# A change to a kernel

A Trainium2 kernel in raw Bass. Each change is traced through the code before it is run; then its result is given, and at the end why.

## The inputs

From the reference program:

~~~python
D_MODEL = 1024
BATCH = 1
SEQ = 256
DEPTH = 2
GRID_W = 64
CTX_LEN = 256
FNET_GROUPS = 4
FNET_GROUP_DIM = 128
FNET_WIDTH = FNET_GROUPS * FNET_GROUP_DIM
NA_HEADS = 8
NA_HEAD_DIM = 64
NA_WIDTH = NA_HEADS * NA_HEAD_DIM
NA_KH = 8
NA_KW = 16
NA_SCALE = NA_HEAD_DIM ** -0.5
MLA_HEADS = 8
MLA_Q_LORA = 256
MLA_KV_LORA = 128
MLA_NOPE_DIM = 64
MLA_ROPE_DIM = 32
MLA_V_DIM = 64
MLA_WIDTH = MLA_HEADS * MLA_V_DIM
MLA_SCALE = (MLA_NOPE_DIM + MLA_ROPE_DIM) ** -0.5
ATTN_BLOCK = 128
ROPE_BASE = 10000.0
N_BRANCH = 3
BRANCH_DIM = 512
FFN_HIDDEN = -(-8 * D_MODEL // (3 * 256)) * 256
NORM_EPS = 1e-5
DEEPNORM_ALPHA = (2 * DEPTH) ** 0.25
DEEPNORM_BETA = (8 * DEPTH) ** -0.25
IN_SIZES = (FNET_WIDTH, NA_WIDTH, NA_WIDTH, NA_WIDTH, MLA_Q_LORA, MLA_KV_LORA, MLA_ROPE_DIM, N_BRANCH * D_MODEL)
IN_DIM = int(sum(IN_SIZES))
IN_OFFSETS = [int(v) for v in np.cumsum(IN_SIZES)[:-1]]
N_MIXERS = 2
N_LAYERS_A = (DEPTH + N_MIXERS - 1) // N_MIXERS
LRU_WIDTH = D_MODEL
def setup_inputs(seed=0):
    out = dict(first_inputs(seed))
    for name, value in second_inputs(seed + 1).items():
        if name != "x":
            out[name + "_2"] = value
    return out
def setup_inputs(seed=0):
    import zlib
    import numpy as np
    out = dict(_drawn_inputs(seed))
    spreads = {}
    factors = {'c_ctx': 3.597,
     'b_mod': 3.173,
     'mla_q_norm_g': 8.0,
     'mla_kv_norm_g': 8.0,
     'w_qr': 4.685,
     'na_rpb': 8.0,
     'norm_mix_g_2': 3.459,
     'lru_b_y_2': 8.0,
     'lru_b_in_2': 6.433,
     'lru_conv_b_2': 5.9,
     'lru_b_a_2': 8.0,
     'lru_b_x_2': 8.0,
     'lru_b_out_2': 22.759,
     'norm_ffn_g_2': 3.703,
     'pool_scale_2': 4.201}
    for name, (base, spread) in spreads.items():
        noise = np.random.default_rng([zlib.crc32(name.encode()), seed]).standard_normal(out[name].shape)
        drawn = base * np.exp(spread * noise) if base else spread * noise
        out[name] = jnp.asarray(drawn.astype(out[name].dtype))
    for name, factor in factors.items():
        out[name] = (out[name] * factor).astype(out[name].dtype)
    return out
~~~

## The kernel

This version passes the check below. Parts that the changes do not touch are left out, as marked.

~~~python
from contextlib import ExitStack
import numpy as np
import concourse.bass as bass
from concourse import mybir
F32 = mybir.dt.float32
F32R = mybir.dt.float32r
ALU = mybir.AluOpType
ACT = mybir.ActivationFunctionType
AX = mybir.AxisListType
P = 128
D = 1024
KT = D // P
SEQ = 256
CTX = 256
TOK = SEQ + CTX
# ... lines 16 to 72 left out
        at = C_DFT + 256 + half * SEQ
# ... lines 74 to 82 left out
class Quiet:
# ... lines 84 to 88 left out
class Counts:
    def __init__(self, eng, sems, own, dry=False):
        self.eng, self.sems, self.names, self.dry = eng, sems, own, dry
        self.start = {n: 0 for n in sems}
        self.count = {n: 0 for n in own}
        self.turn, self.stride = None, {}
        self.bank = {}
    def s(self, name):
        return self.start[name]
    def value(self, name, value):
        if self.turn is not None and self.stride.get(name):
            assert value > 0, (name, value)
            return self.turn * self.stride[name] + value
        assert value > 0 or self.dry, (name, value)
        return value
    def at(self, name, further=0):
        return self.value(name, self.start[name] + further)
    def own(self, name):
        return self.value(name, self.count[name])
    def up(self, name, by=1):
        assert name in self.names, name
        self.count[name] += by
        return self.sems[name]
# ... lines 112 to 118 stand in the diff
    "dve": ["weight_low", "dve_read", "side_summed", "side_flipped", "side_added", "dve_done", "centred", "input_low", "one_minus_a2", "scanned",
            "max_done", "probs_ready", "branch_low", "keys_copied", "hidden_low", "var_done",
            "rotary_copied", "rotated_done", "lambda_done", "bias_done", "latent_normed", "copied_out"],
# ... lines 122 to 128 stand in the diff
    offset = [16512]
    def sb(name, shape, dt=F32, at=None):
        size = 4
        for s in shape[1:]:
            size *= s
        if at is None:
            at = offset[0]
# ... lines 136 to 142 left out
        def at(shift):
            return [both[:, j * n + shift:(j + 1) * n + shift].rearrange("p (k t) -> p k t", k=rows) for j in range(2)]
# ... lines 145 to 150 left out
    SIDE = sb("SIDE", [P, KT, 512])
# ... lines 152 to 156 left out
    CC = sb("CC", [P, KT, 32])
    CON = sb("CON", [P, C_KEEP])
    ONES = sb("ONES", [P, P])
    MODROW = sb("MODROW", [P, 512])
    DER = sb("DER", [P, 12, KT])
# ... lines 162 to 164 left out
    def reg(name, at, shape, dt=F32):
        return sb(name, shape, dt, at=REG + 4 * at)
# ... lines 167 to 193 left out
    SQR = reg("SQR", 11264, [P, 2, TOK])
    MU = reg("MU", 11776, [P, TOK])
    RSTD = reg("RSTD", 12288, [P, TOK])
# ... lines 197 to 213 left out
    PS = [stack.enter_context(nc.psum_tensor(f"ps{b}", [P, 512], F32)) for b in range(8)]
    sem = {n: stack.enter_context(nc.semaphore(n)) for names in OWN.values() for n in names}
# ... lines 216 to 220 left out
    W96 = SIDE[:, 0:3, :].rearrange("p a b -> p (a b)").rearrange("p (k h c) -> p k h c", k=2, h=HEADS)
    WUK = SIDE[:, 3, :]
    WUV = SIDE[:, 4, :]
# ... lines 224 to 240 left out
    def gather_flipped(e):
        blocks = MODROW[:, :].rearrange("p (q a r) -> p q a r", q=4, a=4)
# ... lines 243 to 246 left out
    class Side:
        flip_at = 3
        def __init__(self, mat, chunk, per_turn=0):
            self.mat, self.chunk, self.per_turn = mat, chunk, per_turn
        def at(self, K):
            return self.chunk if not self.per_turn or K.turn is None else K.turn * self.per_turn + self.chunk
        def sp(self, e, K, j):
            if K.s("side_rows") + j:
# ... lines 255 to 260 stand in the diff
                e.wait_ge(sem["values_done"], K.at("values_done"))
            src = rows(wmod[self.mat])
            c = self.at(K)
# ... lines 264 to 269 stand in the diff
            if K.s("side_added") + j:
                e.wait_ge(sem["side_added"], K.at("side_added", j))
            for b in (4, 5):
                reader, count = K.bank[b]
                e.wait_ge(sem[reader], K.value(reader, count))
            for k in range(KT):
                g = k % 4
                ins = e.matmul(PS[4][32 * g:32 * g + 32, :], CC[:, k, :], SIDE[:, k, :], start=k < 4, stop=k >= 4)
            ins.then_inc(K.up("side_rows"), 1)
        def flip(self, e, K, j):
            e.wait_ge(sem["side_rows"], K.at("side_rows", j + 1))
            e.transpose(MODROW[:, :], PS[4][:, :]).then_inc(K.up("side_flipped"), 1)
        def pe_turn(self, e, K, j):
            e.wait_ge(sem["side_flipped"], K.at("side_flipped", j + 1))
            gather_flipped(e).then_inc(K.up("side_turned"), 1)
            for b in (4, 5):
                K.bank[b] = ("side_added", K.s("side_added") + j + 1)
        def dve(self, e, K, j):
            e.wait_ge(sem["side_turned"], K.at("side_turned", j + 1))
# ... lines 289 to 291 left out
            dyn = K.turn is not None and self.per_turn
            dst = MODT[:, self.mat, bass.ds(4 * c, 4), :] if dyn else MODT[:, self.mat, 4 * c:4 * c + 4, :]
            bias = VEC[:, t, bass.ds(4 * c + (r + first), 4)] if dyn else VEC[:, t, r + first + 4 * c:r + first + 4 * c + 4]
            ps = PS[5][:, 0:12].rearrange("p (q v) -> p q v", v=3)
            e.tensor_tensor(dst, ps, bias.unsqueeze(2).to_broadcast([P, 4, 3]), ALU.add) \
                .then_inc(K.up("side_added"), 1)
    class SideOnDve(Side):
        flip_at = 2
# ... lines 300 to 306 stand in the diff
            for k in self.parts.get(m, ()):
                v = CC[:, k, self.v:self.v + 1]
                if k == 0:
                    e.wait_ge(sem["side_loaded"], K.at("side_loaded", 16))
                    e.tensor_scalar(MODROW[:, :], SIDE[:, k, :], v, None, ALU.mult).then_inc(K.up("dve_done"), 1)
                    continue
                e.wait_ge(sem["dve_done"], K.own("dve_done"))
                last = k == KT - 1
                e.scalar_tensor_tensor(out=MODROW[:, :], in0=SIDE[:, k, :], scalar=v, in1=MODROW[:, :], op0=ALU.mult,
                                       op1=ALU.add).then_inc(K.up("side_summed" if last else "dve_done"), 1)
        def flip(self, e, K, j):
            e.wait_ge(sem["side_summed"], K.own("side_summed"))
            e.transpose(VAR[:, :], MODROW[:, :]).then_inc(K.up("dve_done"), 1)
            e.wait_ge(sem["dve_done"], K.own("dve_done"))
            e.tensor_reduce(SIDESUM[:, :], VAR[:, :].rearrange("p (b i) -> p b i", i=32), AX.X, ALU.add) \
                .then_inc(K.up("side_flipped"), 1)
        def pe_turn(self, e, K, j):
            reader, count = K.bank[5]
            e.wait_ge(sem[reader], K.value(reader, count))
            e.wait_ge(sem["side_flipped"], K.at("side_flipped", j + 1))
            blocks = SIDESUM[:, :].rearrange("p (q a) -> p q a", a=4)
            for a in range(4):
                ins = e.matmul(PS[5][32 * a:32 * a + 32, 0:4], CON[:, C_SEL:C_SEL + 32], blocks[:, :, a],
                               start=True, stop=True)
            ins.then_inc(K.up("side_turned"), 1)
            K.bank[5] = ("side_added", K.s("side_added") + j + 1)
        def dve(self, e, K, j):
            e.wait_ge(sem["side_turned"], K.at("side_turned", j + 1))
            c = self.at(K)
            name, first = bmod[self.mat]
            t, r = place[name]
            dyn = K.turn is not None and self.per_turn
            dst = MODT[:, self.mat, bass.ds(4 * c, 4), self.v] if dyn else MODT[:, self.mat, 4 * c:4 * c + 4, self.v]
            bias = VEC[:, t, bass.ds(4 * c + (r + first), 4)] if dyn else VEC[:, t, r + first + 4 * c:r + first + 4 * c + 4]
            e.tensor_tensor(dst, PS[5][:, 0:4], bias, ALU.add).then_inc(K.up("side_added"), 1)
    class Unit:
# ... lines 343 to 345 left out
        func = ACT.Copy
# ... lines 347 to 382 left out
        def split_act(self, e, K, m, loads):
# ... lines 384 to 386 left out
            e.activation(SH[:, m, 0:kt, :], RAW[p][:, 0:kt, o:o + P], ACT.Copy).then_inc(K.up("weight_high"), 1)
        def split_dve(self, e, K, m):
            p = m // 2
            e.wait_ge(sem["weight_high"], K.at("weight_high", m + 1))
# ... lines 391 to 402 left out
        def pe(self, e, K):
# ... lines 404 to 406 left out
            for m, k in self.order():
                if self.side and (m, k) == (3, 0) and not self.by_k:
                    self.side.pe_rows(e, K, 0)
# ... lines 410 to 414 left out
                if k == 0:
                    e.wait_ge(sem["weight_low"], K.at("weight_low", m - 3))
                    reader, count = K.bank[self.bank0 + m]
                    e.wait_ge(sem[reader], K.value(reader, count))
# ... lines 419 to 426 left out
                if k == self.kt - 1:
                    ins.then_inc(K.up("products"), 1)
            if self.side:
                self.side.pe_turn(e, K, 0)
            fa, fd = K.s("act_read"), K.s("dve_read")
            for m in range(4):
                if self.read[m] == "a":
                    fa += 1
                    K.bank[self.bank0 + m] = ("act_read", fa)
# ... lines 436 to 442 left out
        def freed(self, m):
            return 4 if self.hold else m + 1
        def act(self, e, K):
            for m in range(4):
                if self.mid and m == 2:
                    self.mid.act(e, K)
                e.wait_ge(sem["products"], K.at("products", self.freed(m)))
# ... lines 450 to 455 stand in the diff
            for m in range(4):
                if self.side and m == 0 and (self.by_k or self.hold):
                    self.side.flip(e, K, 0)
                if self.side and m == self.side.flip_at and not (self.by_k or self.hold):
                    self.side.flip(e, K, 0)
                if self.mid and m >= 2:
                    (self.mid.dve_spread if m == 2 else self.mid.dve_scale)(e, K)
                e.wait_ge(sem["products"], K.at("products", m + 1))
                self.read_dve(e, K, m)
                if m == 3 and self.side:
                    self.side.dve(e, K, 0)
                if self.nxt:
                    self.nxt.split_dve(e, K, m)
# ... lines 469 to 479 stand in the diff
            unit.loaded = True
        def sp(self, e, K):
            self.unit.load(e, K)
        def pe(self, e, K):
            pass
        pool = pe
        def act(self, e, K):
# ... lines 487 to 491 left out
    class Columns(Unit):
# ... lines 493 to 497 left out
    class Copied(Columns):
        read = "aaaa"
        def read_act(self, e, K, m):
            c0, c1 = self.wide(m)
            e.activation(self.dst(m), PS[m][:, 0:c1 - c0], self.func, scale=self.scale).then_inc(K.up("act_read"), 1)
    class Features(Copied):
# ... lines 504 to 506 left out
    class Compressed(Copied):
        def wide(self, m):
            return self.tokens if m < 2 else (0, TOK)
    class Gelu(Copied):
        def read_act(self, e, K, m):
            i = self.tile0 + m
            e.activation(GB[:, i, :], PS[self.bank0 + m][:, 0:SEQ], ACT.Gelu_apprx_tanh, bias=vec("lru_b_y_2", i)) \
                .then_inc(K.up("act_read"), 1)
    class GeluLru(Gelu):
        def split_next(self, e, K, tiles):
            for m in tiles:
                e.wait_ge(sem["products"], K.at("products", m + 1))
                self.nxt.split_act(e, K, m, 2)
        def act(self, e, K):
# ... lines 521 to 524 left out
            for k in range(KT):
                e.wait_ge(sem["one_minus_a2"], K.at("one_minus_a2", 4 * (k // 4) + 4))
                e.activation(LT[:, k, :], LT[:, k, :], ACT.Sqrt).then_inc(K.up("root_done"), 1)
# ... lines 528 to 530 left out
        def pool(self, e, K):
            for k in range(KT):
                e.wait_ge(sem["act_read"], K.at("act_read", k - 7))
                e.tensor_tensor(GI[:, k, :], GI[:, k, :], XC[:, k, :], ALU.mult).then_inc(K.up("gated_done"), 1)
        def scan(self, e, K, half):
            t = slice(4 * half, 4 * half + 4)
            e.wait_ge(sem["root_done"], K.at("root_done", 4 * half + 4))
            e.wait_ge(sem["gated_done"], K.at("gated_done", 4 * half + 4))
            e.tensor_tensor(GI[:, t, :], GI[:, t, :], LT[:, t, :], ALU.mult).then_inc(K.up("dve_done"), 1)
            e.wait_ge(sem["dve_done"], K.own("dve_done"))
# ... lines 541 to 547 left out
                e.tensor_tensor(XR[:, t, 0:SEQ], LA[:, t, :], LA[:, t, :], ALU.mult).then_inc(K.up("dve_done"), 1)
                e.wait_ge(sem["dve_done"], K.own("dve_done"))
# ... lines 550 to 557 left out
    class Values(Columns):
        read = "aaaa"
        hold = True
        def pe(self, e, K):
            for t in range(4):
                if t == 2 and self.side:
                    self.side.pe_rows(e, K, 0)
                reader, count = K.bank[t]
                e.wait_ge(sem[reader], K.value(reader, count))
# ... lines 567 to 576 left out
                ins.then_inc(K.up("products"), 1)
# ... lines 578 to 580 left out
        def act(self, e, K):
            for m in range(4):
                e.wait_ge(sem["products"], K.at("products", m + 1))
# ... lines 584 to 586 left out
        def read_act(self, e, K, m):
            e.activation(NV[:, m, :], PS[m][:, :], ACT.Copy).then_inc(K.up("act_read"), 1)
    class Branch(Columns):
        kt = 4
        read = "dddd"
        def read_dve(self, e, K, m):
# ... lines 593 to 595 left out
            e.wait_ge(sem["act_read"], K.at("act_read", -4 + m + 1))
# ... lines 597 to 602 left out
            e.tensor_tensor(acc, acc, tmp, ALU.add).then_inc(K.up("dve_done"), 1)
            e.wait_ge(sem["dve_done"], K.own("dve_done"))
            if self.b == 2:
                high, low = H_IN[self.layer]
                e.tensor_copy(high[:, i, c0:c1], acc).then_inc(K.up("dve_done"), 1)
                e.wait_ge(sem["dve_done"], K.own("dve_done"))
                e.tensor_tensor(low[:, i, c0:c1], acc, high[:, i, c0:c1].bitcast(F32), ALU.subtract) \
                    .then_inc(K.up("hidden_low"), 1)
    def stats_pool(e, K, first, tokens, mean):
        c0, c1 = tokens
        def total(t):
            e.wait_ge(sem["dve_read"], K.at("dve_read", t % 4 + 1))
            so_far = X[:, 0, c0:c1]
            if t > 1:
                e.wait_ge(sem["pool_done"], K.own("pool_done"))
                so_far = S1[:, c0:c1]
            e.tensor_tensor(S1[:, c0:c1], so_far, X[:, t, c0:c1], ALU.add).then_inc(K.up("pool_done"), 1)
        def add_square(t):
            e.wait_ge(sem["tile_squared"], K.at("tile_squared", t + 1 if first else t - 2))
            if t > 1:
                e.wait_ge(sem["square_added"], K.own("square_added"))
            e.tensor_tensor(S2[:, c0:c1], S2[:, c0:c1], SQR[:, t % 2, c0:c1], ALU.add).then_inc(K.up("square_added"), 1)
# ... lines 625 to 630 left out
    class Residual(Columns):
        read = "dddd"
        stats = True
        def read_dve(self, e, K, m):
            i = self.tile0 + m
            c0, c1 = self.tokens
            if self.folded and m == 0:
                e.wait_ge(sem["pool_done"], K.at("pool_done"))
# ... lines 639 to 642 left out
        def dve(self, e, K):
            if self.first and self.stats and K.turn is not None:
                e.wait_ge(sem["pool_done"], K.at("pool_done"))
# ... lines 646 to 649 left out
        def pool(self, e, K):
            if self.stats:
                stats_pool(e, K, self.first, self.tokens, self.mean)
        def read_act(self, e, K, m):
# ... lines 654 to 658 left out
            if t >= 3:
                e.wait_ge(sem["square_added"], K.at("square_added", t - 4))
            elif t == 0 and K.s("square_added"):
                e.wait_ge(sem["square_added"], K.at("square_added"))
            to = S2[:, c0:c1] if t == 0 else SQR[:, t % 2, c0:c1]
            e.activation(to, X[:, t, c0:c1], ACT.Square).then_inc(K.up("tile_squared"), 1)
    class UpGated(Columns):
# ... lines 666 to 671 left out
        def read_act(self, e, K, m):
            if m < 2:
                c0, c1 = self.tokens
                e.wait_ge(sem["dve_read"], K.at("dve_read", m - 1))
                e.activation(SG[:, m, c0:c1], PS[m][:, 0:c1 - c0], ACT.Silu).then_inc(K.up("act_read"), 1)
        def read_dve(self, e, K, m):
# ... lines 678 to 682 left out
            e.wait_ge(sem["act_read"], K.at("act_read", j + 1))
# ... lines 684 to 686 left out
            e.tensor_copy(high[:, h, c0:c1], HT[:, j, c0:c1]).then_inc(K.up("dve_done"), 1)
            e.wait_ge(sem["dve_done"], K.own("dve_done"))
# ... lines 689 to 691 left out
    class UpSquared(Columns):
        read = "dddd"
        tokens = (0, SEQ)
        def read_act(self, e, K, m):
            e.activation(SG4[:, m, :], PS[m][:, 0:SEQ], ACT.Relu).then_inc(K.up("act_read"), 1)
        def read_dve(self, e, K, m):
            h = self.h0 + m
            e.wait_ge(sem["act_read"], K.at("act_read", m + 1))
# ... lines 700 to 704 left out
            e.tensor_copy(high[:, h, 0:SEQ], ht).then_inc(K.up("dve_done"), 1)
            e.wait_ge(sem["dve_done"], K.own("dve_done"))
# ... lines 707 to 717 left out
    class Norm:
# ... lines 719 to 728 left out
        def pe(self, e, K):
# ... lines 730 to 733 left out
            if self.stats:
                c0, c1 = self.tokens
                reader, count = K.bank[6]
                e.wait_ge(sem[reader], K.value(reader, count))
# ... lines 738 to 741 left out
        def pe_sums(self, e, K):
            c0, c1 = self.tokens
            if K.s("square_added"):
                e.wait_ge(sem["square_added"], K.at("square_added"))
                e.wait_ge(sem["pool_done"], K.at("pool_done"))
            else:
                e.wait_ge(sem["dve_done"], K.at("dve_done"))
            for b in (6, 7):
                reader, count = K.bank[b]
                e.wait_ge(sem[reader], K.value(reader, count))
# ... lines 752 to 768 left out
        def dve_spread(self, e, K):
# ... lines 770 to 776 left out
            if self.mean:
                e.tensor_scalar(MU[:, c0:c1], PS[6][:, 0:n], 1.0 / D, None, ALU.mult).then_inc(K.up("dve_done"), 1)
                e.wait_ge(sem["dve_done"], K.own("dve_done"))
                e.tensor_tensor(var, MU[:, c0:c1], MU[:, c0:c1], ALU.mult).then_inc(K.up("dve_done"), 1)
                e.wait_ge(sem["dve_done"], K.own("dve_done"))
                e.scalar_tensor_tensor(out=var, in0=PS[7][:, 0:n], scalar=1.0 / D, in1=var, op0=ALU.mult,
                                       op1=ALU.subtract).then_inc(K.up("dve_done"), 1)
                e.wait_ge(sem["dve_done"], K.own("dve_done"))
                e.tensor_scalar(var, var, 0.0, self.eps, ALU.max, ALU.add).then_inc(K.up("var_done"), 1)
            else:
                sums = PS[6 if self.summed else 7]
                e.tensor_scalar(var, sums[:, 0:n], 1.0 / D, self.eps, ALU.mult, ALU.add).then_inc(K.up("var_done"), 1)
# ... lines 789 to 792 left out
            e.wait_ge(sem["root_done"], K.at("root_done", 1))
            e.reciprocal(RSTD[:, c0:c1], var).then_inc(K.up("dve_done"), 1)
        def dve(self, e, K):
# ... lines 796 to 800 left out
            e.wait_ge(sem["dve_done"], K.own("dve_done"))
            high, low = A_IN[self.home]
            def centre(k):
# ... lines 804 to 807 left out
                if self.mean:
                    if k >= 2 or self.split:
                        e.tensor_tensor(t, X[:, k, c0:c1], MU[:, c0:c1], ALU.subtract).then_inc(K.up("dve_done"), 1)
                        e.wait_ge(sem["dve_done"], K.own("dve_done"))
                    e.tensor_tensor(t, t, RSTD[:, c0:c1], ALU.mult).then_inc(K.up("centred"), 1)
                else:
                    e.tensor_tensor(t, X[:, k, c0:c1], RSTD[:, c0:c1], ALU.mult).then_inc(K.up("centred"), 1)
# ... lines 815 to 819 left out
                    e.wait_ge(sem["modulated"], K.at("modulated", k + 1))
                    a = A32[:, k % 2, c0:c1]
                    e.tensor_copy(high[:, k, c0:c1], a).then_inc(K.up("dve_done"), 1)
                    e.wait_ge(sem["dve_done"], K.own("dve_done"))
# ... lines 824 to 846 left out
                    e.wait_ge(sem["x_normed"], K.own("x_normed"))
# ... lines 848 to 853 left out
                        e.wait_ge(sem["x_normed"], K.own("x_normed"))
# ... lines 855 to 863 left out
        def pool(self, e, K):
            pass
# ... lines 866 to 913 left out
    class Fourier:
# ... lines 915 to 920 left out
        def pe(self, e, K):
            e.wait_ge(sem["act_read"], K.at("act_read", -4))
            e.wait_ge(sem["constants_loaded"], K.at("constants_loaded"))
            for b in (4, 5, 6, 7):
                reader, count = K.bank[b]
# ... lines 926 to 980 left out
            e.wait_ge(sem["act_read"], K.at("act_read"))
# ... lines 982 to 986 left out
    class Attention:
# ... lines 988 to 1011 left out
        def pe(self, e, K):
            V = NV if self.kind == "na" else MV
            e.wait_ge(sem["act_read"], K.at("act_read"))
# ... lines 1015 to 1019 left out
            def free(b):
                reader, count = K.bank[b]
# ... lines 1022 to 1076 left out
        def act(self, e, K):
# ... lines 1078 to 1095 left out
            def out(pair):
                t, tok, ps = self.outputs(pair)
# ... lines 1098 to 1107 left out
        def dve(self, e, K):
# ... lines 1109 to 1117 left out
                    e.wait_ge(sem["dve_done"], K.own("dve_done"))
# ... lines 1119 to 1124 left out
                e.wait_ge(sem["dve_done"], K.own("dve_done"))
                pr = PR[:, n % 2, 0:c1 - c0]
                e.tensor_scalar(pr, pr, rinv, None, ALU.mult).then_inc(K.up("probs_ready"), 1)
            def out(pair):
                t, tok, ps = self.outputs(pair)
# ... lines 1130 to 1147 left out
            e.wait_ge(sem["act_read"], K.own("act_read"))
# ... lines 1149 to 1151 left out
    class LatentNorm:
        def __init__(self, layer, nq):
            self.layer, self.nq = layer, nq
        def pe(self, e, K):
            nq = self.nq
            for b in (5, 6, 7):
                reader, count = K.bank[b]
# ... lines 1159 to 1180 left out
            e.tensor_tensor(KEYROPE[64:96, :], PS[5][64:96, 0:SEQ], SIN, ALU.mult).then_inc(K.up("dve_done"), 1)
            e.tensor_tensor(KR[64:96, 0:SEQ], KR[64:96, 0:SEQ], COS, ALU.mult).then_inc(K.up("dve_done"), 1)
            e.wait_ge(sem["dve_done"], K.own("dve_done"))
# ... lines 1184 to 1187 left out
            e.wait_ge(sem["root_done"], K.at("root_done", 2))
            e.reciprocal(RT[:, 0, 0:nq], RT[:, 0, 0:nq]).then_inc(K.up("dve_done"), 1)
            e.wait_ge(sem["dve_done"], K.own("dve_done"))
# ... lines 1191 to 1195 left out
            e.wait_ge(sem["dve_done"], K.own("dve_done"))
            e.scalar_tensor_tensor(out=CKV[:, :], in0=CKV[:, :], scalar=vec("mla_kv_norm_g", l), in1=RT[:, 1, :],
                                   op0=ALU.mult, op1=ALU.mult).then_inc(K.up("latent_normed"), 1)
    class Latent:
# ... lines 1200 to 1204 left out
        def pe(self, e, K):
            nq = self.nq
            for b in (4, 5, 6, 7):
                reader, count = K.bank[b]
# ... lines 1209 to 1211 left out
            def rotate(j):
                if j < 2:
                    reader, count = K.bank[j]
# ... lines 1215 to 1259 left out
                e.tensor_tensor(t, rotated, sin, ALU.mult).then_inc(K.up("dve_done"), 1)
                e.tensor_tensor(q, q, cos, ALU.mult).then_inc(K.up("dve_done"), 1)
                e.wait_ge(sem["dve_done"], K.own("dve_done"))
# ... lines 1263 to 1272 left out
    class Start:
# ... lines 1274 to 1283 left out
            e.wait_ge(sem["dve_done"], K.at("dve_done", 1))
# ... lines 1285 to 1287 left out
            e.wait_ge(sem["dve_done"], K.at("dve_done", 1))
# ... lines 1289 to 1292 left out
                    e.wait_ge(sem["dve_done"], K.at("dve_done", 4 + 2 * k - 3))
# ... lines 1294 to 1297 left out
        def dve(self, e, K):
# ... lines 1299 to 1302 left out
            def add(k):
                if k:
                    e.wait_ge(sem["dve_done"], K.own("dve_done"))
                e.wait_ge(sem["dve_read"], K.at("dve_read", k + 1))
                if k:
                    e.tensor_tensor(S1[:, :], S1[:, :], X[:, k, :], ALU.add).then_inc(K.up("dve_done"), 1)
                else:
                    e.tensor_copy(S1[:, :], X[:, k, :]).then_inc(K.up("dve_done"), 1)
                e.wait_ge(sem["act_done"], K.at("act_done", k + 1))
                square = NT[:, k % 2, :]
                if k:
                    e.tensor_tensor(S2[:, :], S2[:, :], square, ALU.add).then_inc(K.up("dve_done"), 1)
                else:
                    e.tensor_copy(S2[:, :], square).then_inc(K.up("dve_done"), 1)
# ... lines 1317 to 1341 left out
        def pool(self, e, K):
            pass
    class EarlySides:
# ... lines 1345 to 1358 left out
                e.wait_ge(sem["side_turned"], K.at("side_turned", j + 1))
# ... lines 1360 to 1362 left out
        def pe(self, e, K):
            e.wait_ge(sem["silu_done"], K.at("silu_done"))
            for b in range(4, 7):
                reader, count = K.bank[b]
# ... lines 1367 to 1377 left out
            for j in range(4):
# ... lines 1379 to 1381 left out
                if j:
                    e.wait_ge(sem["side_added"], K.at("side_added", j))
                gather_flipped(e).then_inc(K.up("side_turned"), 1)
# ... lines 1385 to 1387 left out
        def pool(self, e, K):
            pass
    DIMS = {1: "a -> a", 2: "a b -> (a b)", 3: "a b c -> (a b c)"}
    class LruOut:
# ... lines 1392 to 1397 left out
        def pool(self, e, K):
            for j, k in enumerate(self.tiles):
                e.wait_ge(sem["scanned"], K.at("scanned", k - 7))
                e.wait_ge(sem["act_read"], K.at("act_read", j - 3))
                e.tensor_tensor(XC[:, k, :], XC[:, k, :], GB[:, k, :], ALU.mult).then_inc(K.up("gated_done"), 1)
        def dve(self, e, K):
            e.wait_ge(sem["products"], K.at("products", -self.products))
            for j, k in enumerate(self.tiles):
                e.wait_ge(sem["gated_done"], K.at("gated_done", j + 1))
                e.tensor_copy(Y8H[:, k, :], XC[:, k, :]).then_inc(K.up("dve_done"), 1)
                e.wait_ge(sem["dve_done"], K.own("dve_done"))
                e.tensor_tensor(Y8L[:, k, :], XC[:, k, :], Y8H[:, k, :].bitcast(F32), ALU.subtract) \
                    .then_inc(K.up("hidden_low"), 1)
    class LruBias:
# ... lines 1412 to 1414 left out
        def pool(self, e, K):
            e.wait_ge(sem["centred"], K.at("centred"))
            e.wait_ge(sem["side_added"], K.at("side_added"))
            e.tensor_tensor(DER[:, 8, :], vec("lru_b_out_2", 0, 8), mod(2, 2, 2), ALU.mult).then_inc(K.up("pool_done"), 1)
            e.wait_ge(sem["pool_done"], K.own("pool_done"))
            for k in range(KT):
                e.tensor_scalar(X[:, k, 0:SEQ], X[:, k, 0:SEQ], DER[:, 8, k:k + 1], None, ALU.add) \
                    .then_inc(K.up("pool_done"), 1)
    class Conv(Copied):
# ... lines 1424 to 1427 left out
        def read_act(self, e, K, m):
            i = self.tile0 + m
            e.activation(XR[:, i, 3:3 + SEQ], PS[m][:, 0:SEQ], ACT.Identity, bias=vec("lru_b_in_2", i)) \
                .then_inc(K.up("act_read"), 1)
            if i == 0:
                e.wait_ge(sem["dve_done"], K.at("dve_done", 1))
            e.wait_ge(sem["act_read"], K.own("act_read"))
            e.activation(XC[:, i, :], XR[:, i, 0:SEQ], ACT.Identity, bias=vec("lru_conv_b_2", i),
                         scale=vec("lru_conv_w_2", i)).then_inc(K.up("tap_done"), 1)
        def read_dve(self, e, K, m):
# ... lines 1438 to 1440 left out
            for t in range(1, 4):
                e.scalar_tensor_tensor(out=xc, in0=XR[:, i, t:t + SEQ], scalar=vec("lru_conv_w_2", 8 * t + i),
                                       in1=xc, op0=ALU.mult, op1=ALU.add).then_inc(K.up("dve_done"), 1)
                e.wait_ge(sem["dve_done"], K.own("dve_done"))
            e.tensor_copy(Y8H[:, i, :], xc).then_inc(K.up("dve_done"), 1)
            e.wait_ge(sem["dve_done"], K.own("dve_done"))
            e.tensor_tensor(Y8L[:, i, :], xc, Y8H[:, i, :].bitcast(F32), ALU.subtract).then_inc(K.up("hidden_low"), 1)
    class Gates(Columns):
# ... lines 1449 to 1451 left out
        def pe(self, e, K):
            for p in range(2):
                for i in range(KT):
# ... lines 1455 to 1457 left out
                    if p == 0:
                        reader, count = K.bank[i]
                        e.wait_ge(sem[reader], K.value(reader, count))
                    else:
                        e.wait_ge(sem["act_read"], K.at("act_read", i + 1))
# ... lines 1463 to 1470 left out
                    ins.then_inc(K.up("products"), 1)
            for i in range(KT):
                K.bank[i] = ("act_read", K.s("act_read") + KT + i + 1)
        def act(self, e, K):
            for p in range(2):
                for i in range(KT):
                    e.wait_ge(sem["products"], K.at("products", KT * p + i + 1))
                    e.activation((GI if p else LA)[:, i, :], PS[i][:, 0:SEQ], ACT.Sigmoid,
                                 bias=vec("lru_b_x_2" if p else "lru_b_a_2", i)).then_inc(K.up("act_read"), 1)
                for m in range(2):
                    self.nxt.split_act(e, K, 2 * p + m, 2)
                if p == 0:
                    e.wait_ge(sem["lambda_done"], K.at("lambda_done"))
                    e.wait_ge(sem["act_read"], K.own("act_read"))
                    for k in range(KT):
                        e.activation(LT[:, k, :], LA[:, k, :], ACT.Tanh, scale=DER[:, 7, k:k + 1]) \
                            .then_inc(K.up("act_done"), 1)
            e.wait_ge(sem["act_done"], K.own("act_done"))
# ... lines 1489 to 1491 left out
    class PoolMix(Residual):
# ... lines 1493 to 1496 left out
        def pe(self, e, K):
            for b in (4, 5, 6, 7):
                reader, count = K.bank[b]
                e.wait_ge(sem[reader], K.value(reader, count))
# ... lines 1501 to 1514 left out
            def tokens(g):
                reader, count = K.bank[g]
                e.wait_ge(sem[reader], K.value(reader, count))
# ... lines 1518 to 1523 left out
                ins.then_inc(K.up("products"), 1)
# ... lines 1525 to 1544 left out
        def read_act(self, e, K, m):
            to = S2[:, :] if m == 0 else SQR[:, m % 2, :]
            e.wait_ge(sem["dve_read"], K.at("dve_read", m + 1))
            if m == 3:
                e.wait_ge(sem["square_added"], K.at("square_added", 1))
            elif m == 0:
                e.wait_ge(sem["square_added"], K.at("square_added"))
            e.activation(to.rearrange("p (j n) -> p j n", j=2), X[:, 2 * m:2 * m + 2, 0:SEQ], ACT.Square) \
                .then_inc(K.up("tile_squared"), 1)
        def pool(self, e, K):
            for m in range(1, 3):
                e.wait_ge(sem["tile_squared"], K.at("tile_squared", m + 1))
                if m > 1:
                    e.wait_ge(sem["square_added"], K.own("square_added"))
                e.tensor_tensor(S2[:, :], S2[:, :], SQR[:, m % 2, :], ALU.add).then_inc(K.up("square_added"), 1)
    class Finish:
        def pool(self, e, K):
            pass
        def pe(self, e, K):
            for b in range(4):
                reader, count = K.bank[b]
                e.wait_ge(sem[reader], K.value(reader, count))
            e.wait_ge(sem["x_normed"], K.at("x_normed"))
# ... lines 1568 to 1577 left out
        def act(self, e, K):
            for n in range(1, 4, 2):
                e.wait_ge(sem["x_turned"], K.at("x_turned", n + 1))
                e.activation(OUTS[:, n // 2, 512:1024], PS[n][:, :], ACT.Copy).then_inc(K.up("act_done"), 1)
        def sp(self, e, K):
            for t in range(2):
                e.wait_ge(sem["copied_out"], K.at("copied_out", t + 1))
                e.wait_ge(sem["act_done"], K.at("act_done", t + 1))
# ... lines 1586 to 1588 left out
    class LruConst:
# ... lines 1590 to 1597 left out
                e.wait_ge(sem["dve_done"], K.own("dve_done"))
# ... lines 1599 to 1615 left out
        def act(self, e, K):
            e.wait_ge(sem["lambda_done"], K.at("lambda_done", 1))
            e.activation(DER[:, 8, :], DER[:, 8, :], ACT.Exp, scale=-1.0).then_inc(K.up("silu_done"), 1)
    def prep_ln(gname, bname, row, alpha, mat, chunk_sc, streams):
        def f(e, K):
            e.tensor_scalar(DER[:, 0, :], vec(gname, row, 8), alpha, None, ALU.mult).then_inc(K.up("dve_done"), 1)
            e.tensor_scalar(DER[:, 1, :], vec(bname, row, 8), alpha, None, ALU.mult).then_inc(K.up("dve_done"), 1)
            if mat is not None:
                e.wait_ge(sem["side_added"], K.own("side_added"))
# ... lines 1625 to 1628 left out
    def prep_gain(mat, chunk, streams):
        def f(e, K):
            e.wait_ge(sem["side_added"], K.own("side_added"))
            for s in range(streams):
                e.tensor_scalar(DER[:, 4 + s, :], mod(mat, chunk, s), 1.0, None, ALU.add).then_inc(K.up("dve_done"), 1)
                e.wait_ge(sem["dve_done"], K.own("dve_done"))
        return f
    def prep_rms(gname, row, mat, chunk_sc):
        def f(e, K):
            e.wait_ge(sem["side_added"], K.own("side_added"))
            e.scalar_tensor_tensor(out=DER[:, 2, :], in0=mod(mat, chunk_sc, 2), scalar=1.0,
                                   in1=vec(gname, row, 8), op0=ALU.add, op1=ALU.mult).then_inc(K.up("dve_done"), 1)
            e.wait_ge(sem["dve_done"], K.own("dve_done"))
        return f
    def prep_pool(e, K):
        e.wait_ge(sem["side_added"], K.own("side_added"))
        e.tensor_tensor(DER[:, 3, :], mod(3, 2, 2), vec("pool_scale_2", 0, 8), ALU.mult).then_inc(K.up("dve_done"), 1)
        e.wait_ge(sem["dve_done"], K.own("dve_done"))
# ... lines 1647 to 1655 left out
    def up_gated(l, tokens, col, h0, per, side, by_k=False):
        return UpGated(by_k=by_k, rhs=A_IN[l], layer=l, tokens=tokens, col=col, h0=h0, per_turn=per, side=side, ready=("input_low", True))
# ... lines 1658 to 1661 left out
    for l in range(2):
        N = TOK if l == 0 else SEQ
        streams = N // SEQ
        tok = (0, N)
        it = sides(l)
        if l == 0:
            norm = Norm(tokens=tok, g=lambda k: DER[:, 0, k:k + 1], b=lambda k: DER[:, 1, k:k + 1], split=True, home=0,
# ... lines 1669 to 1672 left out
        first = Copied(w=wi[l], rhs=A_IN[l], cols=(512, 768), tokens=tok, side=next_side(it), scale=NA_SCALE,
# ... lines 1674 to 1677 left out
        seq.append(Copied(w=wi[l], rhs=A_IN[l], cols=(1024, 1280), side=next_side(it), dst=lambda m: NK[:, m, :]))
        if l == 1:
            seq.append(LruConst())
        seq.append(Features(w=wi[l], rhs=A_IN[l], cols=(0, 256), tokens=tok, side=next_side(it), dst=lambda m, N=N: FT[:, m, 0:N]))
        seq.append(Values(w=wi[l], rhs=A_IN[l], cols=(1536, 1792), side=next_side(it)))
        def gate(b, half, side=True):
            g0 = 2464 + b * D + half * 512
            return Copied(w=wi[l], rhs=A_IN[l], cols=(g0, g0 + 256), tokens=tok, side=next_side(it) if side else None,
                          func=ACT.Sigmoid, dst=lambda m, N=N: GATE[:, m, 0:N])
        def branch(b, half):
            return Branch(layer=l, rhs=Y_IN[l], w=A["w_branch"][l][b], cols=(half * 512, half * 512 + 256), tokens=tok, b=b, half=half,
                          ready=("branch_low", False))
        seq += [gate(0, 0), Fourier(streams), branch(0, 0), gate(0, 1), branch(0, 1), Attention("na", streams)]
        seq.append(Compressed(w=wi[l], rhs=A_IN[l], cols=(2048, 2304), offs=(0, P, 0, 64), tokens=tok,
# ... lines 1692 to 1695 left out
        seq += [hosting, LoadLatentWeights(l), branch(1, 0), gate(1, 1, side=False), branch(1, 1)]
        seq += [Latent(l, N), Attention("mla", streams)]
        seq += [gate(2, 0), branch(2, 0), gate(2, 1), branch(2, 1)]
        for half in range(2):
            seq.append(Residual(w=A["w_out"][l], cols=(half * 512, half * 512 + 256), tokens=tok, rhs=H_IN[l],
                                ready=("hidden_low", True), late=4 if half == 0 else 0, side=next_side(it), tile0=4 * half, first=half == 0,
                                scale=lambda s, i: DER[:, 4 + s, i:i + 1], prep=prep_gain(l, 2, streams) if half == 0 else None))
        seq.append(Norm(tokens=tok, home=l, g=lambda k: DER[:, 0, k:k + 1], b=lambda k: DER[:, 1, k:k + 1],
                        sc=lambda s, k: DER[:, 2 + s, k:k + 1], sh=lambda s, k, l=l: mod(l, 3, s, k),
                        prep=prep_ln("ln1_g", "ln1_b", 8 * l, ALPHA, l, 4, streams)))
        assert next(it, None) is None, "a modulation chunk has no place"
        def down(krow, kt, half, per, side, last):
            return Down(rhs=H_IN[l], w=A["w_ffn_down"][l], cols=(half * 512, half * 512 + 256), tokens=tok, krow=krow, kt=kt,
                        rhs_count=kt, per_turn=per, side=side, tile0=4 * half, first=half == 0, stats=last, late=0 if half else 2,
# ... lines 1710 to 1721 stand in the diff
        seq.append(Norm(tokens=tok, g=lambda k: DER[:, 0, k:k + 1], b=lambda k: DER[:, 1, k:k + 1],
                        sc=lambda s, k: DER[:, 2 + s, k:k + 1], sh=lambda s, k: mod(1, 0, s, k),
                        to=None if final else "a", stats=final,
                        prep=prep_ln("ln2_g", "ln2_b", 8 * l, 1.0 if final else ALPHA, None if final else 1, 1, 2)))
    lat = (0, SEQ)
    def rms(gname, row, mat, chunk, **kw):
        return Norm(tokens=lat, mean=False, write_x=False, eps=RMS_EPS, sc=lambda s, k: DER[:, 2, k:k + 1],
                    sh=lambda s, k: mod(mat, chunk, 2, k), prep=prep_rms(gname, row, mat, chunk + 1), **kw)
    def mlp(layer):
        w1, w2 = A["ffn_w1_2"][layer], A["ffn_w2_2"][layer]
        def part(base, per, first, last=False):
            units = [UpSquared(rhs=A_IN[1], by_k=first and u == 0, w=w1, cols=(base * P + 512 * u, base * P + 512 * u + 256), per_turn=per * P, h0=4 * u,
                               ready=("input_low", True)) for u in range(2)]
            units += [Down(rhs=H_IN[1], w=w2, cols=(half * 512, half * 512 + 256), tokens=lat, krow=base, kt=8, per_turn=per,
                           tile0=4 * half, first=half == 0, stats=last, mean=False, rhs_count=8,
                           late=0 if half else 4,
                           scale=lambda s, i: mod(2 + layer, 5, 2, i)) for half in range(2)]
# ... lines 1739 to 1750 left out
    seq += [Residual(w=A["lru_w_out_2"][0], cols=(half * 512, half * 512 + 256), tokens=lat, tile0=4 * half,
                     first=half == 0, mean=False, folded=half == 0, rhs=(Y8H, Y8L), ready=("hidden_low", True),
                     late=0 if half else 4, scale=lambda s, i: mod(2, 2, 2, i)) for half in range(2)]
# ... lines 1754 to 1756 left out
    seq.append(PoolMix(w=A["pool_w_2"][0], tokens=lat, mean=False, prep=prep_pool, scale=lambda s, i: DER[:, 3, i:i + 1]))
    seq.append(rms("norm_ffn_g_2", 8, 3, 3, paired=True))
    mlp(1)
    seq.append(Norm(tokens=lat, mean=False, write_x=False, eps=RMS_EPS, to="out", g=lambda k: vec("final_norm_g_2", k)))
# ... lines 1761 to 1794 left out
        for engine in ENGINES:
# ... lines 1796 to 1801 left out
        K = Counts(eng, sems, OWN[engine])
# ... lines 1803 to 1859 left out
~~~

## The check

Each version is built for the chip and then run in the instruction-level simulator with its race detector on. The run must end, and the outputs must be finite and agree with the reference within bounds. A version can fail by a data race, a semaphore race, a deadlock, NaN or inf, wrong values, a read of memory that it has not written, or a refusal by the build. The simulator fills memory that was never written with NaN and refuses most reads of bytes that still belong to an earlier tile.

## Change 1, to the kernel above

~~~diff
--- before.py
+++ after.py
@@ -112,7 +112,7 @@
 OWN = {
     "sp": ["pair0_loaded", "pair1_loaded", "tokens_loaded", "vectors_loaded", "chunk0_loaded", "chunk1_loaded",
            "chunk2_loaded", "chunk3_loaded", "side_loaded", "out_done"],
-    "act": ["weight_high", "act_read", "act_done", "x_normed", "modulated", "root_done",
+    "act": ["side_scaled", "weight_high", "act_read", "act_done", "x_normed", "modulated", "root_done",
             "exp_done", "turned_copied", "branch_high", "features_copied", "queries_copied", "constants_loaded",
             "rpb_loaded", "latent_w_loaded", "latent_squared", "silu_done", "last_squared", "normed_squared", "decay_done",
             "tap_done", "tile_squared"],
@@ -122,7 +122,7 @@
     "pe": ["products", "squares_added", "side_rows", "side_turned", "sums_done", "scores_done", "probs_turned",
            "values_done", "features_done", "tokens_done", "squares_summed", "qkv_done", "rotary_done", "x_turned",
            "vectors_turned"],
-    "pool": ["pool_done", "gated_done", "square_added"],
+    "pool": ["pool_done", "gated_done", "square_added", "product_added"],
 }
 def build(nc, A, out, const):
     stack = ExitStack()
@@ -255,6 +255,8 @@
                 e.wait_ge(sem["side_rows"], K.at("side_rows", j))
             if K.s("side_summed"):
                 e.wait_ge(sem["side_summed"], K.at("side_summed"))
+            if K.s("side_scaled"):
+                e.wait_ge(sem["side_scaled"], K.at("side_scaled"))
             if K.s("qkv_done"):
                 e.wait_ge(sem["qkv_done"], K.at("qkv_done"))
             if K.s("values_done"):
@@ -264,6 +266,10 @@
             s = src[:, :, c * 512:(c + 1) * 512] if K.turn is None or not self.per_turn else src[:, :, bass.ds(c * 512, 512)]
             e.dma_start(SIDE[:, :, :], s).then_inc(K.up("side_loaded", 16), 16)
         def sums(self, e, K, m):
+            pass
+        def products(self, e, K, m):
+            pass
+        def pool(self, e, K):
             pass
         def pe_rows(self, e, K, j):
             e.wait_ge(sem["side_loaded"], K.at("side_loaded", 16 * (j + 1)))
@@ -300,7 +306,8 @@
         def __init__(self, mat, chunk, per_turn=0, parts=((0, range(0, 3)), (1, range(3, KT)))):
             super().__init__(mat, chunk, per_turn)
             self.v = 0 if mat < 2 else 2
-            self.parts = dict(parts)
+            if parts:
+                self.parts = dict(parts)
         def pe_rows(self, e, K, j):
             pass
         def sums(self, e, K, m):
@@ -450,6 +457,8 @@
                 self.read_act(e, K, m)
                 if self.nxt:
                     self.nxt.split_act(e, K, m, 1 if self.loaded else 2)
+                if self.side:
+                    self.side.products(e, K, m)
         def dve(self, e, K):
             if self.side:
                 self.side.sums(e, K, -1)
@@ -469,11 +478,45 @@
                 if self.side:
                     self.side.sums(e, K, m)
         def pool(self, e, K):
-            pass
+            if self.side:
+                self.side.pool(e, K)
         def read_act(self, e, K, m):
             pass
         def read_dve(self, e, K, m):
             pass
+    class SideOnAct(SideOnDve):
+        parts = {0: range(0, 4), 1: range(4, KT)}
+        scaled = (RSTD, MU)
+        def sums(self, e, K, m):
+            pass
+        def flip(self, e, K, j):
+            pass
+        def products(self, e, K, m):
+            for k in self.parts.get(m, ()):
+                if k == 0:
+                    e.wait_ge(sem["side_loaded"], K.at("side_loaded", 16))
+                    e.wait_ge(sem["side_added"], K.at("side_added"))
+                    e.wait_ge(sem["square_added"], K.at("square_added"))
+                if k >= 3:
+                    e.wait_ge(sem["product_added"], K.at("product_added", k - 2))
+                to = self.scaled[k % 2] if k else MODROW
+                e.activation(to[:, :], SIDE[:, k, :], ACT.Copy, scale=CC[:, k, self.v:self.v + 1]) \
+                    .then_inc(K.up("side_scaled"), 1)
+        def pool(self, e, K):
+            for k in range(1, KT):
+                e.wait_ge(sem["side_scaled"], K.at("side_scaled", k + 1))
+                if k > 1:
+                    e.wait_ge(sem["product_added"], K.own("product_added"))
+                e.tensor_tensor(MODROW[:, :], MODROW[:, :], self.scaled[k % 2][:, :], ALU.add) \
+                    .then_inc(K.up("product_added"), 1)
+        def pe_turn(self, e, K, j):
+            reader, count = K.bank[5]
+            e.wait_ge(sem[reader], K.value(reader, count))
+            e.wait_ge(sem["product_added"], K.at("product_added", KT - 1))
+            for q in range(4):
+                ins = e.matmul(PS[5][:, q:q + 1], MODROW[:, q * P:(q + 1) * P], ONES[:, 0:1], start=True, stop=True)
+            ins.then_inc(K.up("side_turned"), 1)
+            K.bank[5] = ("side_added", K.s("side_added") + j + 1)
     class First:
         def __init__(self, unit):
             self.unit = unit
@@ -1710,12 +1753,12 @@
                         scale=lambda s, i: DER[:, 4 + s, i:i + 1],
                         prep=prep_gain(l, 5, streams) if half == 0 else None)
         if l == 0:
-            hosted = [Side(1, 3), SideOnDve(1, 4), SideOnDve(1, 5), Side(1, 6), Side(1, 7)]
+            hosted = [Side(1, 3), SideOnAct(1, 4, 0, None), SideOnDve(1, 5), Side(1, 6), Side(1, 7)]
         else:
             hosted = [Side(2, c) for c in range(7, 12)]
         seq += [up_gated(l, tok, 2048 + 256 * u, 2 * u, 0, hosted[u], by_k=u == 0) for u in range(3)]
         seq += [down(16, 6, half, 0, hosted[3 + half], False) for half in range(2)]
-        body = [up_gated(l, tok, 256 * u, 2 * u, 1024, SideOnDve(3, u, 6) if l == 0 else None) for u in range(4)]
+        body = [up_gated(l, tok, 256 * u, 2 * u, 1024, SideOnAct(3, u, 6, None) if l == 0 else None) for u in range(4)]
         body += [down(0, 8, half, 8, SideOnDve(3, 4 + half, 6, DOWN_PARTS) if l == 0 else None, True) for half in range(2)]
         seq.append(("loop", 2, body))
         final = l == 1
~~~

### Trace

1. Hunks in order.
- `OWN`: adds `side_scaled` (ACT) and `product_added` (Pool).
- `Side.sp`: one more wait before the DMA into `SIDE`.
- `Side`: empty `products` and `pool`.
- `SideOnDve.__init__`: `parts=None` leaves the class attribute in force.
- `Unit.act`: calls `side.products` after each m. `Unit.pool`: calls `side.pool`.
- `SideOnAct`: ACT scales `SIDE` into `MODROW`, `MU`, `RSTD`; Pool adds them into `MODROW`; PE sums over partitions into `PS[5]`.
- Uses: `SideOnAct(1, 4, 0, None)` at the second hosted up unit, and `SideOnAct(3, u, 6, None)` in four loop units.

2. Arguments. `SideOnAct(3, u, 6, None)` gives mat 3, chunk u, per_turn 6, v = 2, as the old constructor did. `if parts:` is false, so `parts` is `{0: range(0,4), 1: range(4,8)}`. All eight k are covered. The hosted one has mat 1, chunk 4, v = 0. Indices are unchanged.

3. Buffer handshake, by hand. ACT k=0 writes `MODROW` (scaled 1), k=1 `MU` (2), k=2 `RSTD` (3). k=3 writes `MU` again and waits `product_added` ≥ start+1. Pool's add k=1, which reads `MU`, is its first increment. k=4 waits for 2, the `RSTD` reader. k=7 waits for 5, and add 5 reads `MU`. Every reuse is covered. Pool add k waits `side_scaled` ≥ start+k+1: for k=1 that is 2, so both `MODROW` and `MU` are written.

4. Pool against Pool. The Trainium skill (GPSIMD Engine Reference) says consecutive Pool instructions are no barrier between its cores. Here add k>1 waits `K.own("product_added")`, so each read-modify-write of `MODROW` follows the previous one's completion. Closed.

5. Is `MODROW` free when ACT writes k=0? Its earlier users are DVE's `transpose` or sums, PE's `gather_flipped`, and, for u=1..3, the previous `SideOnAct`. ACT waits `K.at("side_added")`. That increment comes from DVE after `side_turned`, which PE raises after reading `MODROW` (for a `SideOnDve`, after DVE's own `transpose` has read it). For hosted unit 1 this covers `Side(1, 3)`; for loop u=0 at turn 0 it covers `Side(1, 7)`; at turn 1 it covers the second Down's `SideOnDve`. In the other direction, the next DVE writer of `MODROW` (hosted unit 2, or the first Down even at `sums(-1)`) follows DVE's own wait on `side_turned`. PE raises that after waiting for add 7 and reading `MODROW`. Closed.

6. Are `MU` and `RSTD` free? `SQR` starts at 11264 with 2×512 words, so `SQR[:, 1]` is 11776..12287, exactly `MU`. `RSTD` is 12288..12799, beyond it. Squares are read by Pool in `add_square`, which raises `square_added`. ACT waits `K.at("square_added")` at k=0, so turn 1's u=0 comes after all square adds of turn 0's Downs. The square writes are ACT's own and precede those adds.

7. The Norm before the hosted units reads `MU` and `RSTD` on DVE while centring. ACT reaches k=1 of hosted unit 1 after `products` of that unit. PE had to pass `input_low` in unit 0, and each low tile follows its `centred` value. Closed by that chain.

8. After u=3, does Down's ACT `Square` into `SQR[:, 1]` race Pool's reads of `MU`? For t=1 no `square_added` wait is printed. PE, however, waits `product_added` ≥ start+7 in u=3's `pe_turn` before any Down product, and Down's read of X follows DVE's read of those products. The later Norm's DVE writes to `MU` and `RSTD` follow the same way. Other aliases of 12288..12799 lie in lines left out.

9. `SIDE` reuse. SP now waits `side_scaled` at its start value. After hosted unit 1 that is 8; within the loop each turn adds 32, and unit u's start includes 8 per earlier unit. All eight ACT reads precede the next DMA. For a `SideOnDve` host the `side_summed` wait remains, and for a plain `Side`, `side_rows`. ACT waits `side_loaded` +16 before k=0. Each `side_loaded` step is one DMA, and the next DMA is issued only after its consumer. Closed.

10. Can the engines cycle? ACT in unit n: products m=0, `read_act`, `split_act(0)`, k=0..3; then m=1, `split_act(1)`, k=4..7. It waits on `side_added` and `square_added` of earlier units only, and on Pool. Pool waits on ACT alone for these adds: k=3 needs add 1, which needs scaled 2, already issued. PE's `pe_turn` comes after all four products of the unit, so ACT can reach m=1. DVE's `side.dve` at m==3 waits for `side_turned`; its earlier `split_dve(0..2)` need `weight_high` from ACT, and ACT's path to them does not depend on this unit's `side_turned`. `UpGated.read_act` m=0,1 waits `dve_read` at start−1 and start, raised by the previous unit's reads. SP's `side_scaled` wait concerns a finished host; ACT k=4..7 needs only the next unit's first weight pair beyond it. SP's exact load order is left out, but the old DVE sums at m=0,1 sat after `split_dve` of the same pair. No cycle appears.

11. Missing calls? `Residual.pool` overrides `Unit.pool`, and `Values` overrides `act`. If `SideOnAct` sat in either, `product_added` would never come. All five are in `up_gated`, whose printed part overrides neither; lines 666 to 671 are left out. `Down` keeps `SideOnDve`, which needs neither call.

12. Counters. `K.at("side_added")` and `K.at("square_added")` have positive starts: layer 0's Residuals have `stats = True` and ran before. `product_added` has a positive offset. `side_scaled` in `sp` is guarded by `K.s`, and the hosted unit makes it 8 before the loop, so the guard holds on both turns. The missing `dve_done` increments are absorbed because waits are computed from starts. Each new semaphore has one incrementing engine, which completes in order or waits for itself.

13. Matmul. lhsT is `MODROW[:, q*128:(q+1)*128]` (128×128), rhs is `ONES[:, 0:1]`, and the output is `PS[5][:, q:q+1]`. The result at partition j is the sum over p of `MODROW[p, 128q+j]`, that is, channel 128q+j. The old path put channel 128q+32a+r at partition 32a+r, column q: the same. `dve` is inherited and reads `PS[5][:, 0:4]`. Four `start=True` in one bank clear each other's bits, but the Trainium skill (PSUM page) says bits are cleared, not data, and nothing accumulates here. Bank 5's earlier reader is awaited, and `K.bank[5]` is updated. Closed.

14. Operand rules. ACT reads SBUF with a `[P, 1]` fp32 scale, which the ScalarE page allows as a pointer operand; `ACT.Copy` with such a scale is not elsewhere printed. Pool's operands are all SBUF. `ONES` is `[P, P]` F32; its filling is left out. fp32 reassociation changes only rounding.

15. Weighing. The riskiest access is ACT's write to `MU`, which aliases `SQR[:, 1]`; it is closed by the `square_added` wait at k=0 and by PE's wait on add 7. What remains open is unseen aliases of `RSTD` and the builder's view of `Copy` with a pointer scale. The forecast is a pass.

Verdict before the run: it passes the check (chance of passing: 82 in 100).

### Result

The version passed the check. It also gave the right result on a Trainium2 chip.

## Why change 1 passed

A near version failed with a data race:

~~~text
RaceCondition: Single-core race (core 0)
WRITE(SIDE_55) without proper synchronization with prior op READ(SIDE_55) which is DVE instruction #703, but this WRITE is only synchronized with DVE instructions through #702. The current op is SDMA packets on HWDGE queue of SP (qSPDynamicHW) engines 0,1,2,3,4,5,6,7,8,9,10,11,12,13,14,15 (#102 on engine 0).
[cut]
~~~

From that version to this one:

~~~diff
--- before.py
+++ after.py
@@ -497,4 +497,5 @@
                     e.wait_ge(sem["side_loaded"], K.at("side_loaded", 16))
                     e.wait_ge(sem["side_added"], K.at("side_added"))
+                    e.wait_ge(sem["square_added"], K.at("square_added"))
                 if k >= 3:
                     e.wait_ge(sem["product_added"], K.at("product_added", k - 2))
@@ -1753,5 +1754,5 @@
                         prep=prep_gain(l, 5, streams) if half == 0 else None)
         if l == 0:
-            hosted = [Side(1, 3), SideOnAct(1, 4, 0, None), SideOnAct(1, 5, 0, None), Side(1, 6), Side(1, 7)]
+            hosted = [Side(1, 3), SideOnAct(1, 4, 0, None), SideOnDve(1, 5), Side(1, 6), Side(1, 7)]
         else:
             hosted = [Side(2, c) for c in range(7, 12)]
~~~

The easiest place to break is the loop-carried reuse of `SIDE`. `Side.sp` waits for DVE's reads only under `if K.s("side_summed"):`. The loop's Down units still use `SideOnDve`, whose last `SIDE` read raises `side_summed`. The load for u=0 on turn 1 follows the second Down's sums of turn 0, but its guard is decided by the start value before the body.

Here `SideOnDve(1, 5)` runs before the loop, so that start is at least 1 and the wait is emitted, offset by `self.turn * self.stride[name] + value`. `side_scaled` gets its nonzero start from the hosted `SideOnAct`.

The near version hosted two `SideOnAct` units. If no earlier `SideOnDve` exists (`sides` is left out), the start is 0 and the wait vanishes on both turns. The message fits: the SP DMA's write to `SIDE` is ordered only through DVE #702, while #703 still reads it. That #703 is the first sum, k=0 of the second Down, is likely; the message does not name its source line.

The rule is the code's guard, with the checker's demand for an ordered write after read. The added `square_added` wait protects `MU`, which aliases `SQR[:, 1]`; the `SIDE` message does not test it, and no run shown here removes it alone.

The trace in hindsight. The forecast was right. Steps 3 to 9 carried it: the two-buffer handshake, the `MU` alias and the `SIDE` waits. Recounted, 11776..12287, 8 scalings per unit and 32 per turn hold. Step 9 is thin: it says "the `side_summed` wait remains" without testing whether that start is nonzero before the loop. Step 12 made this test for `side_scaled` only, though `SideOnDve(1, 5)` supplies it for `side_summed`. Step 8 left aliases of `RSTD` open, step 10 SP's load order, and step 14 the filling of `ONES` and `Copy` with a pointer scale. The passing simulator and chip runs show the build accepts that operand and the values are right; the unseen lines remain unseen.

To carry over. When a change replaces users of a semaphore before a loop, and waits in the loop are emitted only if its start count is nonzero, check that each such semaphore still has an increment before the loop, including those of the mechanism being replaced.
